# A change to a kernel

A Trainium2 kernel in Tile for eight cores. Each change is traced through the code before it is run; then its result is given, and at the end why.

## The inputs

From the reference program:

~~~python
D_MODEL = 2048
BATCH = 1
SEQ = 256
DEPTH = 2
GRID_W = 64
CTX_LEN = 256
HEAD_DIM = 128
NA_HEADS = 8
NA_WIDTH = NA_HEADS * HEAD_DIM
NA_KH_MAX = 8
NA_KW = 16
S5_WIDTH = 1024
S5_GROUP = 16
S5_GROUPS = S5_WIDTH // S5_GROUP
S5_STATE = 64
DT_MIN = 1e-3
DT_MAX = 1e-1
GQA_HEADS = 16
GQA_KV_HEADS = 4
GQA_WIDTH = GQA_HEADS * HEAD_DIM
GQA_KV_WIDTH = GQA_KV_HEADS * HEAD_DIM
ROPE_THETA = 10000.0
Q_BLOCK = 128
EVEN_IN = 4 * NA_WIDTH + 2 * S5_WIDTH
EVEN_OUT = NA_WIDTH + S5_WIDTH
ODD_IN = 2 * GQA_WIDTH + 2 * GQA_KV_WIDTH
DN_ALPHA = (2 * DEPTH) ** 0.25
DN_BETA = (8 * DEPTH) ** -0.25
LN_EPS = 1e-6
RMS_EPS = 1e-6
kernel_name = "hybrid_natten_s5_gqa_flow_backbone"
~~~

The reference program's inputs, by name, type and shape, before any split over the cores:

~~~text
x: bfloat16 [1, 256, 2048]
c: bfloat16 [1, 2048]
ctx: bfloat16 [1, 256, 2048]
c_ctx: bfloat16 [2048]
ada_w: bfloat16 [2, 2048, 6144]
ada_b: bfloat16 [2, 6144]
ln_g: bfloat16 [2, 2048]
ln_b: bfloat16 [2, 2048]
ev_w_in: bfloat16 [1, 2048, 6144]
ev_w_out: bfloat16 [1, 2048, 2048]
na_rpb: bfloat16 [1, 8, 15, 31]
s5_a_re: bfloat16 [1, 2, 64, 64]
s5_a_im: bfloat16 [1, 2, 64, 64]
s5_log_dt: bfloat16 [1, 2, 64]
s5_b_re: bfloat16 [1, 2, 64, 64, 16]
s5_b_im: bfloat16 [1, 2, 64, 64, 16]
s5_c_re: bfloat16 [1, 2, 64, 16, 64]
s5_c_im: bfloat16 [1, 2, 64, 16, 64]
s5_d: bfloat16 [1, 1024]
s5_glu_w: bfloat16 [1, 1024, 1024]
s5_glu_b: bfloat16 [1, 1024]
od_w_in: bfloat16 [1, 2048, 5120]
od_w_out: bfloat16 [1, 2048, 2048]
q_norm_g: bfloat16 [1, 128]
k_norm_g: bfloat16 [1, 128]
~~~

## The kernel

This version passes the check below. Parts that the changes do not touch are left out, as marked.

~~~python
import math
import numpy as np
import concourse.bass as bass
import concourse.tile as tile
from concourse import mybir
BF = mybir.dt.bfloat16
F16 = mybir.dt.float16
F32 = mybir.dt.float32
F32R = mybir.dt.float32r
ALU = mybir.AluOpType
ACT = mybir.ActivationFunctionType
AX = mybir.AxisListType
ALLC = ("core_a", "core_b", "hbm")
GROUPS = [list(range(8))]
MAGIC = 12582912.0
# ... lines 16 to 21 stand in the diff
        "od_w_out": (None, None, ALLC),
        "s5_glu_w": (None, None, ALLC),
        "s5_glu_b": (None, ALLC),
        "s5_d": (None, ALLC),
# ... lines 26 to 34 left out
def _consts():
# ... lines 36 to 39 left out
    mask = np.concatenate([mask[::-1], mask[::-1]], 0).copy()
# ... lines 41 to 52 left out
    rope = rope.reshape(2, 128, 2, 128).transpose(1, 0, 2, 3).copy()
    gm = np.zeros((128, 8), np.float32)
    for g in range(8):
        gm[16 * g:16 * g + 16, g] = 1.0
# ... lines 57 to 68 left out
    big[:, 209:217] = gm
# ... lines 70 to 76 left out
def kernel(tc, ins, outs):
    nc = tc.nc
    C = _consts()
    pid = nc.sync.partition_id()
    V, S, G, T = nc.vector, nc.scalar, nc.gpsimd, nc.tensor
    def dma(out, in_):
        return nc.sync.dma_start(out=out, in_=in_)
# ... lines 84 to 88 left out
    with tc.sbuf_pool(name="sb", bufs=1) as P, tc.psum_pool(name="ps", bufs=1) as PP, tc.manual_schedule(engines={ENG.PE, ENG.DVE, ENG.Activation, ENG.Pool, ENG.SP}):
        def pt(dt=BF):
            return PP.tile([128, 1024 if dt != F32 else 512], dt, name="pt", tag="pt", bufs=2)
        def pa():
            return PP.tile([128, 512], F32, name="pa", tag="pa", bufs=3)
        def pay():
            return PP.tile([128, 512], F32, name="pay", tag="pay", bufs=1)
# ... lines 96 to 98 left out
        def sm(shape, dt=F32, tg=None):
            _n[0] += 1
            nm = "sm" + str(_n[0])
            return P.tile(shape, dt, name=nm, tag=tg or nm)
        def tt(eng, o, a, b, op):
            eng.tensor_tensor(out=o, in0=a, in1=b, op=op)
        def hold(tile_ap, dep_ap):
            V.tensor_copy(tile_ap, dep_ap)
        xs = P.tile([128, 4, 256], BF, name="xs", tag="xs")
# ... lines 108 to 117 left out
        identf, kk, gm = cst[:, 0:128], cst[:, 128:209], cst[:, 209:217]
# ... lines 119 to 129 left out
        def load_ada(l, s, dep=None):
            t_ = P.tile([128, 16, 256], BF, name="aw", tag="ada", bufs=2)
            if dep is not None:
                hold(t_[0:1, 0, 0:1], dep)
            dma(t_[:], ins["ada_w"][l].rearrange("(p k) n -> p k n", p=128)[:, :, bass.ds(pid * 256 + s * 2048, 256)])
            return t_
# ... lines 136 to 152 left out
        wsec = dict(k=wkq[:, 0], q=wkq[:, 1], u=wuv[:, 0], v=wuv[:, 1], gb=wgg[:, 0], ga=wgg[:, 1])
# ... lines 154 to 170 left out
        identh = P.tile([128, 128], F16, name="identh")
# ... lines 172 to 197 left out
        def frac(eng, x, shape, tg=None):
            r_ = sm(shape, tg=tg)
            eng.tensor_scalar(out=r_[:], in0=x, scalar1=MAGIC, scalar2=MAGIC, op0=ALU.add, op1=ALU.subtract)
            tt(eng, x, x, r_[:], ALU.subtract)
        TP = 2 * math.pi * (1 - 2e-7)
        with multi([xall[:], m0g[:], m0h[:]], 3) as cx:
# ... lines 204 to 243 left out
            t1 = sm([128, 8])
# ... lines 245 to 258 left out
            for i in range(2):
                for d_ in range(2):
                    o_ = 256 * i + 128 * d_
# ... lines 262 to 271 left out
            def bcX(L, hf):
                l_ = L[:, 0:4, 7::-1] if hf == 0 else L[:, 4:8, 0:8]
# ... lines 274 to 278 left out
            CLr = P.tile([128, 8, 9, 16], F16, name="CLr", tag="CLr")
            CLi = P.tile([128, 8, 9, 16], F16, name="CLi")
# ... lines 281 to 306 left out
            def cmul(eng, orr, oi, ar, ai, br, bi, shape):
# ... lines 308 to 311 left out
                m2 = sm(shape)
# ... lines 313 to 317 left out
            fr_b = fre[:].unsqueeze(2).to_broadcast([128, 8, 16])
            fi_b = fim[:].unsqueeze(2).to_broadcast([128, 8, 16])
# ... lines 320 to 322 left out
            Xim = P.tile(s4s, F16, name="Xim", tag="Xim")
            def x_half(hf, eng=V):
                hs = slice(4 * hf, 4 * hf + 4)
                a_ = sm([128, 4, 8, 16], tg=("T2", "T4")[hf])[:]
                b_ = sm([128, 4, 8, 16], tg=("T3", "T5")[hf])[:]
                return [
                    lambda: tt(eng, a_, bcX(Lre, hf), bcB(bre, hf, 8), ALU.mult),
                    lambda: tt(eng, b_, bcX(Lim, hf), bcB(bim, hf, 8), ALU.mult),
                    lambda: tt(eng, Xre[:, hs], a_, b_, ALU.subtract),
                    lambda: tt(eng, a_, bcX(Lre, hf), bcB(bim, hf, 8), ALU.mult),
                    lambda: tt(eng, b_, bcX(Lim, hf), bcB(bre, hf, 8), ALU.mult),
                    lambda: tt(eng, Xim[:, hs], a_, b_, ALU.add),
                ]
            cT = P.tile([128, 2, 8, 16], F32, name="cT", tag="cT")
            for h in range(2):
                V.tensor_copy(cT[64 * h:64 * h + 64].rearrange("p i (d G) c -> p (i d) G c", d=2),
                              ptc[64 * h:64 * h + 64, 0:512].rearrange("p (z G h c) -> p h z G c", z=4, h=2, c=16)[:, h])
            cre, cim = cT[:, 0], cT[:, 1]
            bl = P.tile([128, 2, 8, 2, 16], F16, name="bl", tag="bl")
            G.memset(bl[:], 0.0)
            for ri, b_ in enumerate((bre, bim)):
                for h in range(2):
                    S.copy(bl[64 * h:64 * h + 64, ri, :, h, :], b_[64 * h:64 * h + 64])
            Xp = x_half(1, G)
# ... lines 347 to 352 left out
            hr = P.tile([128, 16, 512], F32R, name="hr", tag="A32")
            h16 = P.tile([128, 16, 512], F16, name="h16", tag="B16")
            xk = xall[:].rearrange("p R m f -> p (R m) f")
            def scale_x(eng, o_, k, ty):
                vi = 1 - ty
                sl = slice(256 * ty, 256 * ty + 256)
                if eng is S:
                    S.mul(o_[:, k, sl], xk[:, k, sl], sc0[:, k, vi:vi + 1])
                else:
                    eng.tensor_scalar_mul(o_[:, k, sl], xk[:, k, sl], sc0[:, k, vi:vi + 1])
            pu = pa()
            for k in range(16):
                for ty in range(2):
                    scale_x(S if (2 * k + ty) % 3 == 2 else V, h16, k, ty)
                T.matmul(pu[:], lhsT=wsec["u"][:, k, :], rhs=h16[:, k, :], start=(k == 0), stop=(k == 15))
            f8 = sm([128, 8])
            V.tensor_scalar(out=f8[:], in0=th[:], scalar1=8.0, scalar2=None, op0=ALU.mult)
            frac(V, f8[:], [128, 8])
# ... lines 371 to 380 stand in the diff
            red = ada_cols(0, 0, aw_sh0, mc0[:, 1])
            red()
            hh = send(cx, 2, m0h[:], mc0[:, 1].rearrange("p b c -> p (b c)"))
            for f_ in CLf[2:]:
# ... lines 385 to 393 left out
            pv = pa()
            def mm_v(k0, k1):
                for k in range(k0, k1):
                    T.matmul(pv[:], lhsT=wsec["v"][:, k, :], rhs=h16[:, k, :], start=(k == 0), stop=(k == 15))
            mm_v(0, 10)
            recv(cx, hh)
        load_w("ga")
        load_w("gb")
        bias = [P.tile([128, 4, 64], BF, name=f"bias{i}") for i in range(2)]
        rp = ins["na_rpb"][0, 0]
        for r in range(4):
            src = bass.AP(rp.tensor, rp.offset + (7 - r) * 31 + 15 - 63, [[1, 64], [31, 4], [1, 64]])
            dma(bias[r // 2][64 * (r % 2):64 * (r % 2) + 64], src)
        glu_w = P.tile([128, 8, 128], BF, name="glu_w")
        dma(cst[:, 217:672], dbig[:, 217:672])
        dma(glu_w[:], ins["s5_glu_w"][0].rearrange("(r p) n -> p r n", p=128))
        aw_gt0 = load_ada(0, 2)
# ... lines 411 to 413 left out
        for m in range(2):
            V.tensor_copy(shv[:, 0, :, m], m0hv[:, :, m])
            tt(V, shv[:, 1, :, m], m0hv[:, :, m], shv[:, 0, :, m], ALU.subtract)
        def sec_bias(s, mul=1.0, act=False):
            pb = psm()
            for k in range(16):
                T.matmul(pb[:, 0:4], lhsT=wsec[s][:, k, :], rhs=sh4[:, k, :], start=(k == 0), stop=(k == 15))
            b_ = sm([128, 2])
            if act:
                j_ = sm([128, 2])
                for v_ in range(2):
                    S.activation(j_[:], pb[:, v_:4:2], ACT.Identity, scale=mul, accum_out=b_[:, v_:v_ + 1])
                return b_
            V.tensor_reduce(out=b_[:], in_=pb[:, 0:4].rearrange("p (h v) -> p v h", h=2), axis=AX.X, op=ALU.add)
            if mul != 1.0:
                V.tensor_scalar_mul(b_[:], b_[:], mul)
            return b_
        uT = P.tile([128, 512], F32, name="uT", tag="uT")
        u16 = P.tile([128, 512], F16, name="u16", tag="u16")
        vT = P.tile([128, 512], F16, name="vT", tag="xs")
        bu = sec_bias("u")
# ... lines 435 to 437 left out
        V.tensor_scalar_mul(bud[:], bu[:], s5df[:])
        for ty in range(2):
            sl = slice(256 * ty, 256 * ty + 256)
            S.activation(u16[:, sl], pu[:, sl], ACT.Identity, bias=bu[:, 1 - ty:2 - ty])
# ... lines 442 to 448 stand in the diff
            for ri, X in enumerate((Xre, Xim)):
                for dG in range(4 * hf, 4 * hf + 4):
                    o_ = 512 * ri + 128 * (dG % 4)
                    T.transpose(ptx[:, o_:o_ + 128], X[:, dG].rearrange("p a b -> p (a b)"), identh[:])
            (S.copy if hf == 1 else V.tensor_copy)(Bc[:, :, 4 * hf:4 * hf + 4, :].rearrange("p r a b -> p r (a b)"), ptx[:].rearrange("p (r f) -> p r f", r=2))
        U1 = P.tile([64, 8, 8, 16], F16, name="U1", tag="CLb")
        p1 = pt(F16)
        uv = u16[:].rearrange("p (j t) -> p t j", t=8)
        for t_ in range(8):
            T.transpose(p1[0:64, 128 * t_:128 * t_ + 128], uv[:, t_, :], identh[:])
        V.tensor_copy(U1[:].rearrange("j g t c -> j t g c"), p1[0:64, :].rearrange("j (t g c) -> j t g c", t=8, g=8))
        bv = sec_bias("v")
        bc_half(1)
        for ty in range(2):
            sl = slice(256 * ty, 256 * ty + 256)
            S.activation(vT[:, sl], pv[:, sl], ACT.Identity, bias=bv[:, 1 - ty:2 - ty])
            S.activation(uT[:, sl], pu[:, sl], ACT.Identity, scale=s5df[:], bias=bud[:, 1 - ty:2 - ty])
        wrs = {}
        def cast_w(s):
            wrs[s] = []
            for kq in range(2):
                wr = P.tile([128, 8, 128], F32R, name="wr", tag="wr", bufs=2)
                (G.tensor_copy if s == "k" else S.copy)(wr[:], wsec[s][:, 8 * kq:8 * kq + 8, :])
# ... lines 472 to 476 left out
        U2r = P.tile([128, 8, 64], F16, name="U2r", tag="U2r")
        p2 = pt(F16)
        for g in range(8):
            T.transpose(p2[:, 64 * g:64 * g + 64], U1[:, g].rearrange("j t c -> j (t c)"), identh[0:64, 0:64])
# ... lines 481 to 487 stand in the diff
        for k in range(5, 8):
            scale_x(S, hr, k, 0)
            scale_x(S, hr, k, 1)
        for k in range(8, 16):
            scale_x(V, hr, k, 1)
            scale_x(S, hr, k, 0)
        vps = [pa(), pa()]
        for ri in range(2):
            for dG in range(8):
                for h in range(2):
# ... lines 498 to 505 stand in the diff
                T.matmul(pp[:], lhsT=wrs[s][k // 8][:, k % 8, :], rhs=hr[:, k, :], start=(k == 0), stop=(k == 15))
            return pp
        def taps_mm(d_):
            pk = psm()
            for Gi in range(4):
                dG = 4 * d_ + Gi
                for ri, CL in enumerate((CLr, CLi)):
                    T.matmul(pk[32 * Gi:32 * Gi + 32, 0:128], lhsT=bl[:, ri, dG].rearrange("p h c -> p (h c)"),
                             rhs=CL[:, dG, 0:8, :].rearrange("p k c -> p (k c)"), start=(ri == 0), stop=(ri == 1),
                             tile_position=(0, 32 * Gi))
# ... lines 516 to 640 stand in the diff
            d = na[qt]
            nk = 2 if qt < 2 else 4
            w_ = 128 * nk
            d["nk"], d["w"] = nk, w_
            ps = d["ps"] = pa()
            T.matmul(ps[:, 0:w_], lhsT=qT[:, 128 * qt:128 * qt + 128], rhs=kT[:, 0:w_], start=True, stop=(qt < 2))
            if qt >= 2:
# ... lines 648 to 654 stand in the diff
            d = na[qt]
            w_ = d["w"]
            ri = sm([128, 1])
            V.reciprocal(ri[:], d["sme"][:])
            pn = P.tile([128, 512], F16, name="pn", tag="pn", bufs=2)
            V.tensor_scalar_mul(pn[:, 0:w_], d["ex"][:, 0:w_], ri[:])
            ptt = pt(F16)
            for kt in range(d["nk"]):
                T.transpose(ptt[:, 128 * kt:128 * kt + 128], pn[:, 128 * kt:128 * kt + 128], identh[:])
            pT = d["pT"] = P.tile([128, 512], F16, name="pT", tag="pT", bufs=2)
            S.copy(pT[:, 0:w_], ptt[:, 0:w_])
        def na_o(qt):
            d = na[qt]
            po = psm()
# ... lines 669 to 674 stand in the diff
        axT = P.tile([128, 2, 512], F32, name="axT", tag="Bc")
# ... lines 676 to 711 stand in the diff
                T.matmul(pg[:], lhsT=glu_w[:, r, :], rhs=zball[:, r, :], start=(r == 0), stop=(r == 7))
            glubh = sm([128, 1])
            V.tensor_scalar_mul(glubh[:], glub[:], 0.5)
            zg = sm([128, 512], tg="T5")
            tt(V, zg[:], zb[:], sgb[:], ALU.mult)
            sg = sm([128, 512], tg="T4")
# ... lines 718 to 727 stand in the diff
            plr = pt()
            T.transpose(plr[:, 0:4], lnr[:, 0, :], identb[0:4, 0:4])
            V.tensor_copy(lnc[:].rearrange("p a b -> p (a b)"), plr[:, 0:4])
            r1 = ada_cols(1, 1, aw_sc1, sc1[:])
            r1()
            V.tensor_scalar_add(sc1[:], sc1[:], 1.0)
            for ab in range(2):
                tt(V, AB[:, ab], sc1[:], lnc[:, ab, :].unsqueeze(2).to_broadcast([128, 2, 2]), ALU.mult)
            recv(cx, ha)
            z16 = P.tile([128, 2, 512], F16, name="z16", tag="z16")
            za = P.tile([128, 2, 512], F16, name="za", tag="CLb")
            zsq = P.tile([128, 2, 512], BF, name="zsq", tag="Xre")
            pys = [pa(), pa()]
            for mt in range(2):
                for k in range(8):
                    T.matmul(pys[mt][:], lhsT=w_out[:, k, 128 * mt:128 * mt + 128], rhs=m0all[:, 0, k, :], start=(k == 0), stop=False)
            r2 = ada_cols(1, 0, aw_sh1, sh1[:])
            r2()
            tt(V, AB[:, 1], AB[:, 1], sh1[:], ALU.add)
# ... lines 747 to 752 left out
        cs = P.tile([8, 768], F32R, name="cs", tag="CLr")
        ab16 = P.tile([128, 16, 8], F16, name="ab16")
        with multi([zall[:], st0g[:]], 3) as cx:
            hzs = []
            for mt in range(2):
                for k in range(8, 16):
                    T.matmul(pys[mt][:], lhsT=w_out[:, k, 128 * mt:128 * mt + 128], rhs=m0all[:, 1, k - 8, :], start=False, stop=(k == 15))
                for ty in range(2):
                    sl = slice(256 * ty, 256 * ty + 256)
                    V.scalar_tensor_tensor(out=z16[:, mt, sl], in0=pys[mt][:, sl], scalar=gt0[:, mt, 1 - ty:2 - ty], in1=axT[:, mt, sl], op0=ALU.mult, op1=ALU.add)
                    V.tensor_scalar_mul(za[:, mt, sl], z16[:, mt, sl], AB[:, 0, mt, 1 - ty:2 - ty])
                hzs.append(send(cx, mt, zall[:, mt], za[:, mt, :]))
                S.activation(zsq[:, mt, :], z16[:, mt, :], ACT.Square)
            hold(w1g[0:1, 0, 0:1], z16[0:1, 1, 511:512])
            dma(w1g[:], odw[:, :, bass.ds(pid * 256 + 3072, 256)])
            aw_gt1 = load_ada(1, 2)
            dma(wo1, ins["od_w_out"][0].rearrange("(k p) n -> p k n", p=128))
            lnbc = P.tile([128, 4, 256], BF, name="lnbc", tag="qT")
            qkg = P.tile([128, 2, 128], BF, name="qkg")
            rope = P.tile([128, 512], F32, name="rope", tag="kT")
            drope = nc.inline_tensor(C["rope"].reshape(128, 512))
            dma2(rope[:], drope[:])
            dma2(qkg[:, 0, :], ins["q_norm_g"][0:1, :].to_broadcast([128, 128]))
            dma2(qkg[:, 1, :], ins["k_norm_g"][0:1, :].to_broadcast([128, 128]))
            for l in range(2):
                dma(lnbc[:, 2 * l, :], ins["ln_g"][l:l + 1, bass.ds(pid * 256, 256)].to_broadcast([128, 256]))
                dma(lnbc[:, 2 * l + 1, :], ins["ln_b"][l:l + 1, bass.ds(pid * 256, 256)].to_broadcast([128, 256]))
            abv = ab16[:].rearrange("p (R m) (v a h) -> p h R m v a", m=2, v=2, a=2)
            abg = ABg[:].rearrange("p R (a m v) -> p R m v a", a=2, m=2)
            for m in range(2):
# ... lines 783 to 788 stand in the diff
                    for mt in range(2):
                        T.matmul(pst[:, 2 * t_ + i:2 * t_ + i + 1], lhsT=src[:, mt, 128 * t_:128 * t_ + 128], rhs=on[:], start=(mt == 0), stop=(mt == 1))
            V.tensor_copy(st0[:], pst[:, 0:8])
            hs = send(cx, 2, st0g[:], st0[:])
            for i, w_ in enumerate((w1a, w1b)):
                pc = pt(F32)
                for k in range(16):
                    T.matmul(pc[0:8, 0:256], lhsT=ab16[:, k, :], rhs=w_[:, k, :], start=(k == 0), stop=(k == 15))
                S.copy(cs[:, 256 * i:256 * i + 256], pc[0:8, 0:256])
# ... lines 798 to 800 left out
        def ln_stats(stg, nt, eps):
            tot = sm([128, nt, 2])
            V.tensor_reduce(out=tot[:].rearrange("p a b -> p (a b)"), in_=stg.rearrange("p R f -> p f R"), axis=AX.X, op=ALU.add)
# ... lines 804 to 808 left out
            V.scalar_tensor_tensor(out=ve[:], in0=tot[:, :, 1], scalar=1.0 / 2048, in1=m2_[:], op0=ALU.mult, op1=ALU.subtract)
            V.tensor_scalar(out=ve[:], in0=ve[:], scalar1=0.0, scalar2=eps, op0=ALU.max, op1=ALU.add)
            rs = sm([128, nt])
            tt(G, rs[:], ve[:], nhalf[:, 0:nt], ALU.pow)
# ... lines 813 to 815 left out
        pX = [pa(), pa()]
        pC = [pa(), pay()]
        pG = [psm(), psm()]
        def mmX(x_, half):
            for k in korder[8 * half:8 * half + 8]:
                T.matmul(pX[x_][:, 0:256], lhsT=zk(k, 2 + x_), rhs=w1a[:, k, :], start=(k == 0), stop=False)
                T.matmul(pX[x_][:, 256:512], lhsT=zk(k, 2 + x_), rhs=w1b[:, k, :], start=False, stop=False)
            if half:
                T.matmul(pX[x_][:], lhsT=lw[:, 256 + 128 * x_:384 + 128 * x_], rhs=cs[:, 0:512], start=False, stop=True)
        def mmC(c_, half):
            for k in korder[8 * half:8 * half + 8]:
                T.matmul(pC[c_][:, 0:256], lhsT=zk(k, c_), rhs=w1a[:, k, :], start=(k == 0), stop=False)
            if half:
                T.matmul(pC[c_][:, 0:256], lhsT=lw[:, 128 * c_:128 * c_ + 128], rhs=cs[:, 0:256], start=False, stop=True)
        def mmG(hd, half):
            for k in korder[8 * half:8 * half + 8]:
                T.matmul(pG[hd][:, 0:256], lhsT=w1g[:, k, 128 * hd:128 * hd + 128], rhs=zall[:, k % 2, k // 2, 256:512], start=(k == 0), stop=False)
# ... lines 833 to 838 left out
        mu0, rs0, ve0 = ln_stats(st0g[:, :, 0:8], 4, 1e-6 * ZS * ZS)
# ... lines 840 to 843 left out
        for ty, o in ((0, 4), (1, 0)):
# ... lines 845 to 848 left out
        for t_ in range(4):
# ... lines 850 to 853 left out
        for t_ in range(2):
# ... lines 855 to 867 left out
        pc = pt(F32)
        for k in range(16):
            T.matmul(pc[0:8, 0:256], lhsT=ab16[:, k, :], rhs=w1g[:, k, :], start=(k == 0), stop=(k == 15))
        S.copy(cs[:, 512:768], pc[0:8, 0:256])
        mmG(0, 1)
        mmG(1, 1)
        rp_t = P.tile([128, 2, 2, 3, 128], F16, name="rp_t", tag="taps")
# ... lines 875 to 878 left out
        for hd, gi in ((0, 1), (1, 0), (2, 0)):
            for t_ in range(2):
                tt(G, rp_t[:, t_, 0, hd, :], rv[:, t_, 0, :], qkf[:, gi, :], ALU.mult)
                tt(G, rp_t[:, t_, 1, hd, 0:64], rv[:, t_, 1, 0:64], qkf[:, gi, 64:128], ALU.mult)
                tt(G, rp_t[:, t_, 1, hd, 64:128], rv[:, t_, 1, 64:128], qkf[:, gi, 0:64], ALU.mult)
        ga_ = sm([128, 256], tg="T3")
        ba_ = sm([128, 256], tg="T4")
        V.tensor_scalar_mul(ga_[:], lnbc[:, 0, :], ALPHA)
        V.tensor_scalar_mul(ba_[:], lnbc[:, 1, :], ALPHA)
        kn = P.tile([128, 4, 128], F16, name="kn", tag="m0b")
        qn = P.tile([128, 2, 2, 128], F16, name="qn", tag="m0a")
        v1 = P.tile([128, 4, 128], F16, name="v1")
        epv = sm([128, 4])
        V.tensor_scalar_mul(epv[:], ve0[:], 1e-6)
        junk = sm([128, 128], tg="T5")
        def rms(t_, pA, nh):
            msq = sm([128, 3])
            for hd in range(nh):
                o_ = 0 if hd == 0 else 128 + 128 * hd
                S.activation(junk[:], pA[:, o_:o_ + 128], ACT.Square, accum_out=msq[:, hd:hd + 1])
            cn = sm([128, 3])
            V.tensor_scalar(out=cn[:, 0:nh], in0=msq[:, 0:nh], scalar1=1.0 / 128, scalar2=epv[:, t_:t_ + 1], op0=ALU.mult, op1=ALU.add)
            tt(G, cn[:, 0:nh], cn[:, 0:nh], nhalf[:, 0:nh], ALU.pow)
            return cn
        for x_ in range(2):
            t_ = 2 + x_
            cn = rms(t_, pX[x_], 3)
            S.mul(v1[:, t_, :], pX[x_][:, 128:256], rs0[:, t_:t_ + 1])
            raw = sm([128, 3, 128], tg="T0")
            for hd in range(3):
                o_ = 0 if hd == 0 else 128 + 128 * hd
                V.tensor_scalar_mul(raw[:, hd, :], pX[x_][:, o_:o_ + 128], cn[:, hd:hd + 1])
            a1 = sm([128, 3, 128], tg="T1")
            a2 = sm([128, 3, 128], tg="T2")
            tt(V, a1[:], raw[:], rp_t[:, x_, 0], ALU.mult)
            tt(V, a2[:].rearrange("p h (s d) -> p h s d", s=2), raw[:].rearrange("p h (s d) -> p h s d", s=2)[:, :, ::-1, :],
               rp_t[:, x_, 1].rearrange("p h (s d) -> p h s d", s=2), ALU.mult)
            tt(V, kn[:, t_, :], a1[:, 0, :], a2[:, 0, :], ALU.add)
            tt(V, qn[:, x_], a1[:, 1:3, :], a2[:, 1:3, :], ALU.add)
        for c_ in range(2):
# ... lines 919 to 924 stand in the diff
            tt(V, gs[:], pG[hd][:, 0:256], rsbc[:], ALU.mult)
            tg = sm([128, 256], tg="gate_gb")
            S.activation(tg[:], gs[:], ACT.Tanh, scale=0.5)
            V.tensor_scalar(out=tg[:], in0=tg[:], scalar1=0.5 * MS, scalar2=0.5 * MS, op0=ALU.mult, op1=ALU.add)
            tt(V, sg1[:, hd, :], tg[:], gs[:], ALU.mult)
        kT1 = P.tile([128, 512], F16, name="kT1", tag="vt")
        qT1 = P.tile([128, 512], F16, name="qT1", tag="u16")
        pkt = pt(F16)
        pqt = pt(F16)
        for t_ in (2, 3, 0, 1):
            T.transpose(pkt[:, 128 * t_:128 * t_ + 128], kn[:, t_, :], identh[:])
        V.tensor_copy(kT1[:], pkt[:, 0:512])
        for x_ in range(2):
            for hd in range(2):
                o_ = 256 * x_ + 128 * hd
                T.transpose(pqt[:, o_:o_ + 128], qn[:, x_, hd, :], identh[:])
        S.copy(qT1[:], pqt[:, 0:512])
        m1T = P.tile([128, 2, 2, 128], F16, name="m1T", tag="zb16")
        m1all = P.tile([128, 2, 8, 256], F16, name="m1all", tag="B16")
        st1g = P.tile([128, 8, 4], F32, name="st1g")
        fall = P.tile([128, 2, 8, 256], BF, name="fall", tag="C16")
        with multi([m1all[:], st1g[:], fall[:]], 5) as cx:
# ... lines 947 to 949 left out
            def at_s(i):
                x_, hd = i // 2, i % 2
                ps = pa()
# ... lines 953 to 957 left out
                S.activation(pe[:], ps[:], ACT.Exp, bias=nmx[:], accum_out=sme[:])
                at[i] = [pe, sme]
            def at_t(i):
                pe, sme = at[i]
                ri = sm([128, 1])
                V.reciprocal(ri[:], sme[:])
                pn = P.tile([128, 512], F16, name="pn", tag="pn", bufs=2)
                V.tensor_scalar_mul(pn[:], pe[:], ri[:])
                ptt = pt(F16)
                for kt in range(4):
                    T.transpose(ptt[:, 128 * kt:128 * kt + 128], pn[:, 128 * kt:128 * kt + 128], identh[:])
                pT = P.tile([128, 512], F16, name="pT", tag="pT", bufs=2)
                S.copy(pT[:], ptt[:, 0:512])
                at[i].append(pT)
            def at_o(i):
                x_, hd = i // 2, i % 2
                po = psm()
                for kt in range(4):
                    T.matmul(po[:, 0:128], lhsT=v1[:, kt, :], rhs=at[i][2][:, 128 * kt:128 * kt + 128], start=(kt == 0), stop=(kt == 3))
                tt(V, m1T[:, x_, hd, :], po[:, 0:128], sg1[:, hd, 128 * x_:128 * x_ + 128], ALU.mult)
                if hd == 1:
                    h1s.append(send(cx, x_, m1all[:, x_], m1T[:, x_].rearrange("p h c -> p (h c)")))
# ... lines 980 to 984 left out
            at_o(0)
            at_s(3)
            at_o(1)
            at_t(2)
# ... lines 989 to 994 stand in the diff
            T.matmul(pr[0:4, 0:256], lhsT=one4[:], rhs=adab[:, 1, 2, :], start=False, stop=True)
            V.tensor_copy(rg1[:], pr[0:4, 0:256])
            pgt = psm()
            T.matmul(pgt[:, 0:256], lhsT=sel[:, 2:130], rhs=rg1[:], start=True, stop=True)
            gtb = P.tile([128, 256], F32, name="gtb")
            V.tensor_scalar_mul(gtb[:], pgt[:, 0:256], 1.0 / MS)
            x1a = P.tile([128, 2, 256], F32, name="x1a", tag="Xim")
            px1 = pt(F16)
            for t_ in range(2):
                for mt in range(2):
                    T.transpose(px1[:, 256 * t_ + 128 * mt:256 * t_ + 128 * mt + 128], z16[:, mt, 256 + 128 * t_:384 + 128 * t_], identh[:])
            for t_ in range(2):
# ... lines 1007 to 1012 stand in the diff
                recv(cx, h1s[t_])
                py = pa()
                for k in range(16):
                    T.matmul(py[:, 0:256], lhsT=m1all[:, t_, k // 2, 128 * (k % 2):128 * (k % 2) + 128], rhs=wo1[:, k, :], start=(k == 0), stop=(k == 15))
                yg = sm([128, 256], tg="T0")
                tt(V, yg[:], py[:, 0:256], gtb[:], ALU.mult)
# ... lines 1019 to 1024 stand in the diff
            hf_ = []
            for t_ in range(2):
                    f_ = sm([128, 256], tg="T2")
                    V.tensor_scalar(out=f_[:], in0=z1[:, t_, :], scalar1=mu1[:, t_:t_ + 1], scalar2=rs1[:, t_:t_ + 1], op0=ALU.subtract, op1=ALU.mult)
                    tt(V, f_[:], f_[:], lnbc[:, 2, :], ALU.mult)
                    tt(V, fin[:, t_, :], f_[:], lnbc[:, 3, :], ALU.add)
# ... lines 1031 to 1033 left out
        for t_ in range(2):
            dma(outs[0][0, 128 * t_:128 * t_ + 128, :].rearrange("p (R c) -> p R c", R=8), fall[:, t_])
~~~

## The check

Each version is built for the chip and then run in the instruction-level simulator with its race detector on. The run must end, and the outputs must be finite and agree with the reference within bounds. A version can fail by a data race, a semaphore race, a deadlock, NaN or inf, wrong values, a read of memory that it has not written, or a refusal by the build. The simulator fills memory that was never written with NaN and refuses most reads of bytes that still belong to an earlier tile. Tile gives a tile its slot at its first write; tiles of one tag take their slots in the order in which the code first writes them, while other ready work may be reordered; a deadlock over slots is found when the kernel is built.

## Change 1, to the kernel above

~~~diff
--- before.py
+++ after.py
@@ -16,6 +16,8 @@
 ALPHA = 4.0 ** 0.25
 ZS = 2.0 ** -8
 MS = 2.0 ** -6
+def tap(name, ap):
+    pass
 def input_shard_spec():
     return {
         "ev_w_out": (None, None, ALLC),
@@ -371,10 +373,10 @@
             phs = sm([128, 8, 64], tg="T0")
             tt(V, phs[:], f8[:].unsqueeze(2).to_broadcast([128, 8, 64]), kk[:, 17:81].unsqueeze(1).to_broadcast([128, 8, 64]), ALU.mult)
             frac(V, phs[:], [128, 8, 64], "T1")
-            sS = sm([128, 8, 64], tg="gate_gb")
-            cS = sm([128, 8, 64], tg="gate_ga")
-            S.activation(sS[:], phs[:], ACT.Sin, scale=TP)
-            S.activation(cS[:], phs[:], ACT.Sin, scale=TP / 2)
+            rot = P.tile([128, 2, 512], F16, name="rot", tag="gate_gb")
+            cSr = sm([128, 8, 64], tg="gate_ga")
+            S.activation(rot[:, 0, :], phs[:].rearrange("p a b -> p (a b)"), ACT.Sin, scale=TP)
+            S.activation(cSr[:], phs[:], ACT.Sin, scale=TP / 2)
             CLf = cl_half(0)
             for f_ in CLf[0:2]:
                 f_()
@@ -442,7 +444,7 @@
         mm_v(10, 16)
         for f_ in x0f[3:]:
             f_()
-        V.scalar_tensor_tensor(out=cS[:], in0=cS[:], scalar=-2.0, in1=cS[:], op0=ALU.mult, op1=ALU.mult)
+        V.scalar_tensor_tensor(out=cSr[:], in0=cSr[:], scalar=-2.0, in1=cSr[:], op0=ALU.mult, op1=ALU.mult)
         Bc = P.tile([128, 2, 8, 128], F16, name="Bc", tag="Bc")
         def bc_half(hf):
             ptx = pt(F16)
@@ -481,7 +483,7 @@
         V.tensor_copy(U2[:].rearrange("p a b -> p (a b)"), p2[:, 0:512])
         S.copy(U2r[:].rearrange("p g (s j) -> p g s j", s=2), p2[:, 0:512].rearrange("p (g s j) -> p g s j", g=8, s=2)[:, :, :, ::-1])
         bc_half(0)
-        V.tensor_scalar_add(cS[:], cS[:], 1.0)
+        V.tensor_scalar_add(rot[:, 1, :], cSr[:].rearrange("p a b -> p (a b)"), 1.0)
         rho = sm([128, 8, 64], tg="rho")
         V.tensor_copy(rho[:], mgk[:, :, 8:9].to_broadcast([128, 8, 64]))
         V.memset(rho[:, :, 0:1], 0.0)
@@ -498,8 +500,43 @@
                     g = 2 * (dG % 4) + h
                     T.matmul(vps[ri][64 * h:64 * h + 64, 64 * dG:64 * dG + 64], lhsT=Bc[:, ri, dG, 64 * h:64 * h + 64],
                              rhs=(U2 if dG < 4 else U2r)[:, g, :], start=True, stop=True, tile_position=(0, 64 * h))
-        kT = P.tile([128, 512], F32, name="kT", tag="kT")
-        qT = P.tile([128, 512], F32, name="qT", tag="qT")
+        sh3 = [128, 512]
+        sSf, cSf = rot[:, 0, :], rot[:, 1, :]
+        vr = sm(sh3, tg="T0")
+        vi_ = sm(sh3, tg="T1")
+        m1 = sm(sh3, tg="T2")
+        m2 = sm(sh3, tg="T3")
+        tt(V, vr[:], vps[0][:], cSf, ALU.mult)
+        tt(V, m1[:], vps[1][:], sSf, ALU.mult)
+        tt(V, vr[:], vr[:], m1[:], ALU.add)
+        tt(V, vi_[:], vps[1][:], cSf, ALU.mult)
+        tt(V, m2[:], vps[0][:], sSf, ALU.mult)
+        tt(V, vi_[:], vi_[:], m2[:], ALU.subtract)
+        rhf = rho[:].rearrange("p a b -> p (a b)")
+        sr = sm(sh3, F16, tg="T4")
+        si = sm(sh3, F16, tg="T5")
+        V.tensor_tensor_scan(out=sr[:], data0=rhf, data1=vr[:], initial=0.0, op0=ALU.mult, op1=ALU.add)
+        V.tensor_tensor_scan(out=si[:], data0=rhf, data1=vi_[:], initial=0.0, op0=ALU.mult, op1=ALU.add)
+        Sre = P.tile([128, 8, 66], F16, name="Sre")
+        Sim = P.tile([128, 8, 66], F16, name="Sim")
+        G.memset(Sre[:, :, 1:2], 0.0)
+        G.memset(Sim[:, :, 1:2], 0.0)
+        n1 = sm(sh3, F16, tg="T0")
+        n2 = sm(sh3, F16, tg="T2")
+        n3 = sm(sh3, F16, tg="T1")
+        n4 = sm(sh3, F16, tg="T3")
+        v3 = lambda a: a[:].rearrange("p (a b) -> p a b", a=8)
+        tt(V, n1[:], sr[:], cSf, ALU.mult)
+        tt(V, n2[:], si[:], sSf, ALU.mult)
+        tt(V, Sre[:, :, 2:66], v3(n1), v3(n2), ALU.subtract)
+        tt(V, n3[:], sr[:], sSf, ALU.mult)
+        tt(V, n4[:], si[:], cSf, ALU.mult)
+        tt(V, Sim[:, :, 2:66], v3(n3), v3(n4), ALU.add)
+        Sb = P.tile([128, 2, 4, 64], F16, name="Sb", tag="cT")
+        for ri, S_ in enumerate((Sre, Sim)):
+            V.tensor_copy(Sb[:, ri].rearrange("p a (s j) -> p a s j", s=2), S_[:, 4:8, 1:65].rearrange("p a (s j) -> p a s j", s=2)[:, :, :, ::-1])
+        kT = P.tile([128, 512], F32R, name="kT", tag="kT")
+        qT = P.tile([128, 512], F32R, name="qT", tag="qT")
         def proj_kq(s):
             pp = pa()
             for k in range(16):
@@ -516,125 +553,71 @@
             kc = sm([128, 8, 16])
             S.copy(kc[:].rearrange("p a b -> p (a b)"), pk[:, 0:128])
             return kc
+        def gate_bias(s):
+            b_ = sec_bias(s, act=True)
+            hb_ = sm([128, 2])
+            S.mul(hb_[:], b_[:], 0.5)
+            return b_, hb_
+        def gate_mm(s, pg, k0, k1):
+            for k in range(k0, k1):
+                T.matmul(pg[:], lhsT=wsec[s][:, k, :], rhs=h16[:, k, :], start=(k == 0), stop=(k == 15))
+        def gate_act(s, pg, bb):
+            th_ = sm([128, 512], tg="T0")
+            for ty in range(2):
+                sl = slice(256 * ty, 256 * ty + 256)
+                S.activation(th_[:, sl], pg[:, sl], ACT.Tanh, scale=0.5, bias=bb[1][:, 1 - ty:2 - ty])
+            return th_
+        def gate_fin(s, pg, bb, th_, scale):
+            o_ = P.tile([128, 512], F32, name="gate_" + s, tag="gate_" + s)
+            V.tensor_scalar(out=th_[:], in0=th_[:], scalar1=0.5 * scale, scalar2=0.5 * scale, op0=ALU.mult, op1=ALU.add)
+            for ty in range(2):
+                sl = slice(256 * ty, 256 * ty + 256)
+                V.scalar_tensor_tensor(out=o_[:, sl], in0=pg[:, sl], scalar=bb[0][:, 1 - ty:2 - ty], in1=th_[:, sl], op0=ALU.add, op1=ALU.mult)
+            return o_
         taps = P.tile([128, 2, 8, 8, 16], F16, name="taps", tag="taps")
+        vt = P.tile([128, 4, 128], F16, name="vt", tag="vt")
+        pvt = pt(F16)
+        for t_ in range(4):
+            T.transpose(pvt[:, 128 * t_:128 * t_ + 128], vT[:, 128 * t_:128 * t_ + 128], identh[:])
+        V.tensor_copy(vt[:].rearrange("p a b -> p (a b)"), pvt[:, 0:512])
         bk = sec_bias("k", act=True)
         kc0 = taps_mm(0)
         pk_ = proj_kq("k")
+        kc1 = taps_mm(1)
         for ty in range(2):
             sl = slice(256 * ty, 256 * ty + 256)
             S.activation(kT[:, sl], pk_[:, sl], ACT.Identity, bias=bk[:, 1 - ty:2 - ty])
         cast_w("q")
-        bq = sec_bias("q", 128.0 ** -0.5, act=True)
-        kc1 = taps_mm(1)
+        for g in range(8):
+            S.mul(taps[:, 1, :, g, :], kc1[:], gm[:, g:g + 1])
+        bga = gate_bias("ga")
+        pga = pa()
+        gate_mm("ga", pga, 0, 16)
         CLb = P.tile([128, 2, 4, 8, 16], F16, name="CLb", tag="CLb")
         for ri, CL in enumerate((CLr, CLi)):
             G.tensor_copy(CLb[:, ri], CL[:, 4:8, 1:9, :][:, :, ::-1, :])
+        tt(G, taps[:, 0], kc0[:].unsqueeze(2).to_broadcast([128, 8, 8, 16]),
+           gm.unsqueeze(1).unsqueeze(3).to_broadcast([128, 8, 8, 16]), ALU.mult)
         flipb = P.tile([128, 128], BF, name="flipb")
         G.tensor_copy(flipb[:], flipf)
         for i in range(2):
             tt(G, bias[i][:], bias[i][:], maskf.unsqueeze(1).to_broadcast([128, 4, 64]), ALU.add)
-        tt(G, taps[:, 0], kc0[:].unsqueeze(2).to_broadcast([128, 8, 8, 16]),
-           gm.unsqueeze(1).unsqueeze(3).to_broadcast([128, 8, 8, 16]), ALU.mult)
-        for g in range(8):
-            S.mul(taps[:, 1, :, g, :], kc1[:], gm[:, g:g + 1])
+        bq = sec_bias("q", 128.0 ** -0.5, act=True)
         pq_ = proj_kq("q")
+        tga = gate_act("ga", pga, bga)
         for ty in range(2):
             sl = slice(256 * ty, 256 * ty + 256)
             S.activation(qT[:, sl], pq_[:, sl], ACT.Identity, bias=bq[:, 1 - ty:2 - ty], scale=128.0 ** -0.5)
-        sh3 = [128, 512]
-        sSf, cSf = sS[:].rearrange("p a b -> p (a b)"), cS[:].rearrange("p a b -> p (a b)")
-        vr = sm(sh3, tg="T0")
-        vi_ = sm(sh3, tg="T1")
-        m1 = sm(sh3, tg="T2")
-        m2 = sm(sh3, tg="T3")
-        tt(V, vr[:], vps[0][:], cSf, ALU.mult)
-        tt(V, m1[:], vps[1][:], sSf, ALU.mult)
-        tt(V, vr[:], vr[:], m1[:], ALU.add)
-        tt(V, vi_[:], vps[1][:], cSf, ALU.mult)
-        tt(V, m2[:], vps[0][:], sSf, ALU.mult)
-        tt(V, vi_[:], vi_[:], m2[:], ALU.subtract)
-        rhf = rho[:].rearrange("p a b -> p (a b)")
-        sr = sm(sh3, tg="T4")
-        si = sm(sh3, tg="T5")
-        V.tensor_tensor_scan(out=sr[:], data0=rhf, data1=vr[:], initial=0.0, op0=ALU.mult, op1=ALU.add)
-        V.tensor_tensor_scan(out=si[:], data0=rhf, data1=vi_[:], initial=0.0, op0=ALU.mult, op1=ALU.add)
-        Sre = P.tile([128, 8, 65], F16, name="Sre")
-        Sim = P.tile([128, 8, 65], F16, name="Sim")
-        G.memset(Sre[:, :, 0:1], 0.0)
-        G.memset(Sim[:, :, 0:1], 0.0)
-        n1 = sm(sh3, tg="T0")
-        n2 = sm(sh3, tg="T2")
-        n3 = sm(sh3, tg="T1")
-        n4 = sm(sh3, tg="T3")
-        v3 = lambda a: a[:].rearrange("p (a b) -> p a b", a=8)
-        tt(V, n1[:], sr[:], cSf, ALU.mult)
-        tt(V, n2[:], si[:], sSf, ALU.mult)
-        tt(V, Sre[:, :, 1:65], v3(n1), v3(n2), ALU.subtract)
-        tt(V, n3[:], sr[:], sSf, ALU.mult)
-        tt(V, n4[:], si[:], cSf, ALU.mult)
-        tt(V, Sim[:, :, 1:65], v3(n3), v3(n4), ALU.add)
-        Sb = P.tile([128, 2, 4, 64], F16, name="Sb", tag="cT")
-        for ri, S_ in enumerate((Sre, Sim)):
-            V.tensor_copy(Sb[:, ri].rearrange("p a (s j) -> p a s j", s=2), S_[:, 4:8, 0:64].rearrange("p a (s j) -> p a s j", s=2)[:, :, :, ::-1])
-        yps = pay()
-        yv = yps[:].rearrange("p (j t) -> p j t", t=8)
-        uv2 = u16[:].rearrange("p (j t) -> p j t", t=8)
-        for tau in range(8):
-            for d_ in range(2):
-                lt = taps[:, d_, tau].rearrange("p g c -> p (g c)")
-                if tau == 0:
-                    T.matmul(yps[:], lhsT=lt, rhs=u16[:], start=(d_ == 0), stop=False)
-                elif d_ == 0:
-                    T.matmul(yv[:, :, tau:8], lhsT=lt, rhs=uv2[:, :, 0:8 - tau], start=False, stop=False)
-                else:
-                    T.matmul(yv[:, :, 0:8 - tau], lhsT=lt, rhs=uv2[:, :, tau:8], start=False, stop=False)
-        Ysb = P.tile([64, 8, 8, 16], F16, name="Ysb", tag="Xim")
-        pys = []
-        for h in range(2):
-            py = pa()
-            rows = slice(64 * h, 64 * h + 64)
-            for Gi in range(4):
-                ops = [(Sre[rows, Gi, 0:64], CLr[rows, Gi, 1:9, :]), (Sim[rows, Gi, 0:64], CLi[rows, Gi, 1:9, :]),
-                       (Sb[rows, 0, Gi, :], CLb[rows, 0, Gi]), (Sb[rows, 1, Gi, :], CLb[rows, 1, Gi])]
-                for i, (l_, r_) in enumerate(ops):
-                    T.matmul(py[0:64, 128 * Gi:128 * Gi + 128], lhsT=l_, rhs=r_.rearrange("p k c -> p (k c)"), start=(i == 0), stop=(i == 3), tile_position=(64 * h, 0))
-            yd = Ysb[:].rearrange("j t (G h) c -> h j t G c", h=2)[h].rearrange("j t G c -> j G t c")
-            (V.tensor_copy if h == 0 else S.copy)(yd, py[0:64, :].rearrange("j (g t c) -> j g t c", g=4, t=8))
-        for t_ in range(8):
-            T.matmul(yv[:, :, t_], lhsT=Ysb[:, t_].rearrange("j g c -> j (g c)"), rhs=identh[0:64, 0:64], start=False, stop=(t_ == 7))
-        ysb = P.tile([128, 512], F32, name="ysb", tag="T5")
-        tt(V, ysb[:], uT[:], yps[:], ALU.add)
-        zb = P.tile([128, 512], F32, name="zb", tag="rho")
-        zb16 = P.tile([128, 512], F16, name="zb16", tag="zb16")
-        S.activation(zb[:], ysb[:], ACT.Gelu_apprx_tanh)
-        V.tensor_copy(zb16[:], zb[:])
-        zball = P.tile([128, 8, 512], F16, name="zball", tag="W8b")
-        m0a = P.tile([128, 512], F16, name="m0a", tag="m0a")
-        m0b = P.tile([128, 512], F16, name="m0b", tag="m0b")
-        m0all = P.tile([128, 2, 8, 512], F16, name="m0all", tag="C16")
-        vt = P.tile([128, 4, 128], F16, name="vt", tag="vt")
-        def proj_v():
-            pvt = pt(F16)
-            for t_ in range(4):
-                T.transpose(pvt[:, 128 * t_:128 * t_ + 128], vT[:, 128 * t_:128 * t_ + 128], identh[:])
-            V.tensor_copy(vt[:].rearrange("p a b -> p (a b)"), pvt[:, 0:512])
-        def gate(s, scale):
-            b_ = sec_bias(s, act=True)
-            hb_ = sm([128, 2])
-            V.tensor_scalar_mul(hb_[:], b_[:], 0.5)
-            pg = pa()
-            for k in range(16):
-                T.matmul(pg[:], lhsT=wsec[s][:, k, :], rhs=h16[:, k, :], start=(k == 0), stop=(k == 15))
-            th_ = sm([128, 512], tg="T0")
-            o_ = P.tile([128, 512], F32, name="gate_" + s, tag="gate_" + s)
-            for ty in range(2):
-                sl = slice(256 * ty, 256 * ty + 256)
-                S.activation(th_[:, sl], pg[:, sl], ACT.Tanh, scale=0.5, bias=hb_[:, 1 - ty:2 - ty])
-            V.tensor_scalar(out=th_[:], in0=th_[:], scalar1=0.5 * scale, scalar2=0.5 * scale, op0=ALU.mult, op1=ALU.add)
-            for ty in range(2):
-                sl = slice(256 * ty, 256 * ty + 256)
-                V.scalar_tensor_tensor(out=o_[:, sl], in0=pg[:, sl], scalar=b_[:, 1 - ty:2 - ty], in1=th_[:, sl], op0=ALU.add, op1=ALU.mult)
-            return o_
+        late = P.tile([128, 4, 16, 256], BF, name="late", tag="A32")
+        w_out, wo1, w1b = late[:, 0], late[:, 1], late[:, 2]
+        odw = ins["od_w_in"][0].rearrange("(k p) n -> p k n", p=128)
+        kvp = pid // 2
+        aw_sc1 = load_ada(1, 1)
+        w1a = P.tile([128, 16, 256], BF, name="w1a", tag="W8a")
+        w1g = P.tile([128, 16, 256], BF, name="w1g", tag="W8c")
+        dma(w1a[:, :, 0:128], odw[:, :, bass.ds(kvp * 128 + 2048, 128)])
+        dma(w1a[:, :, 128:256], odw[:, :, bass.ds(kvp * 128 + 2560, 128)])
+        dma(w_out, ins["ev_w_out"][0].rearrange("(k p) n -> p k n", p=128))
         na = [dict() for _ in range(4)]
         oT = P.tile([128, 512], F32, name="oT", tag="T3")
         def na_s(qt):
@@ -648,7 +631,7 @@
                 T.matmul(ps[:, 256:512], lhsT=flipb[:], rhs=bias[qt - 2][:].rearrange("p a b -> p (a b)"), start=False, stop=True)
             nmx = sm([128, 1])
             V.tensor_reduce(out=nmx[:], in_=ps[:, 0:w_], axis=AX.X, op=ALU.max, negate=True)
-            ex = d["ex"] = P.tile([128, 512], F32, name="ex", tag=("T1", "T2")[qt % 2])
+            ex = d["ex"] = P.tile([128, 512], F16, name="ex", tag=("T1", "T2", "T4", "xs")[qt])
             sme = d["sme"] = sm([128, 1])
             S.activation(ex[:, 0:w_], ps[:, 0:w_], ACT.Exp, bias=nmx[:], accum_out=sme[:])
         def na_t(qt):
@@ -669,6 +652,49 @@
             for kt in range(d["nk"]):
                 T.matmul(po[:, 0:128], lhsT=vt[:, kt, :], rhs=d["pT"][:, 128 * kt:128 * kt + 128], start=(kt == 0), stop=(kt == d["nk"] - 1))
             V.tensor_copy(oT[:, 128 * qt:128 * qt + 128], po[:, 0:128])
+        sga = gate_fin("ga", pga, bga, tga, ZS)
+        yps = pay()
+        yv = yps[:].rearrange("p (j t) -> p j t", t=8)
+        uv2 = u16[:].rearrange("p (j t) -> p j t", t=8)
+        def tau_mm(t0, t1):
+            for tau in range(t0, t1):
+                for d_ in range(2):
+                    lt = taps[:, d_, tau].rearrange("p g c -> p (g c)")
+                    if tau == 0:
+                        T.matmul(yps[:], lhsT=lt, rhs=u16[:], start=(d_ == 0), stop=False)
+                    elif d_ == 0:
+                        T.matmul(yv[:, :, tau:8], lhsT=lt, rhs=uv2[:, :, 0:8 - tau], start=False, stop=False)
+                    else:
+                        T.matmul(yv[:, :, 0:8 - tau], lhsT=lt, rhs=uv2[:, :, tau:8], start=False, stop=False)
+        Ysb = P.tile([64, 8, 8, 16], F16, name="Ysb", tag="Xim")
+        for h in range(2):
+            py = pa()
+            rows = slice(64 * h, 64 * h + 64)
+            for Gi in range(4):
+                ops = [(Sre[rows, Gi, 1:65], CLr[rows, Gi, 1:9, :]), (Sim[rows, Gi, 1:65], CLi[rows, Gi, 1:9, :]),
+                       (Sb[rows, 0, Gi, :], CLb[rows, 0, Gi]), (Sb[rows, 1, Gi, :], CLb[rows, 1, Gi])]
+                for i, (l_, r_) in enumerate(ops):
+                    T.matmul(py[0:64, 128 * Gi:128 * Gi + 128], lhsT=l_, rhs=r_.rearrange("p k c -> p (k c)"), start=(i == 0), stop=(i == 3), tile_position=(64 * h, 0))
+            yd = Ysb[:].rearrange("j t (G h) c -> h j t G c", h=2)[h].rearrange("j t G c -> j G t c")
+            (V.tensor_copy if h == 0 else S.copy)(yd, py[0:64, :].rearrange("j (g t c) -> j g t c", g=4, t=8))
+        na_s(0)
+        tau_mm(0, 3)
+        na_s(1)
+        na_s(2)
+        tau_mm(3, 8)
+        for t_ in range(8):
+            T.matmul(yv[:, :, t_], lhsT=Ysb[:, t_].rearrange("j g c -> j (g c)"), rhs=identh[0:64, 0:64], start=False, stop=(t_ == 7))
+        ysb = P.tile([128, 512], F32, name="ysb", tag="T5")
+        tt(V, ysb[:], uT[:], yps[:], ALU.add)
+        pass
+        zb = P.tile([128, 512], F32, name="zb", tag="rho")
+        zb16 = P.tile([128, 512], F16, name="zb16", tag="zb16")
+        S.activation(zb[:], ysb[:], ACT.Gelu_apprx_tanh)
+        V.tensor_copy(zb16[:], zb[:])
+        zball = P.tile([128, 8, 512], F16, name="zball", tag="W8b")
+        m0a = P.tile([128, 512], F16, name="m0a", tag="m0a")
+        m0b = P.tile([128, 512], F16, name="m0b", tag="m0b")
+        m0all = P.tile([128, 2, 8, 512], F16, name="m0all", tag="C16")
         AB = P.tile([128, 2, 2, 2], F32, name="AB")
         ABg = P.tile([128, 8, 8], F32, name="ABg")
         gt0 = P.tile([128, 2, 2], F32, name="gt0")
@@ -676,36 +702,31 @@
         lnc = P.tile([128, 2, 2], F32, name="lnc")
         sc1 = P.tile([128, 2, 2], F32, name="sc1")
         sh1 = P.tile([128, 2, 2], F32, name="sh1")
-        late = P.tile([128, 2, 16, 256], BF, name="late", tag="A32")
-        w_out, wo1 = late[:, 0], late[:, 1]
         with multi([zball[:], m0all[:], ABg[:]], 4) as cx:
             hz = send(cx, 0, zball[:], zb16[:])
-            hold(w_out[0:1, 0, 0:1], zb16[0:1, 0:1])
-            dma(w_out, ins["ev_w_out"][0].rearrange("(k p) n -> p k n", p=128))
-            aw_sc1 = load_ada(1, 1)
-            for qt in range(3):
-                na_s(qt)
+            hold(w1b[0:1, 0, 0:1], zb16[0:1, 0:1])
+            dma(w1b, odw[:, :, bass.ds(pid * 256, 256)])
+            bgb = gate_bias("gb")
+            pgb = pga
             na_t(0)
+            na_s(3)
             na_t(1)
-            proj_v()
-            na_s(3)
+            pgb = pa()
+            gate_mm("gb", pgb, 0, 4)
             na_o(0)
             na_t(2)
             na_o(1)
+            gate_mm("gb", pgb, 4, 8)
             na_t(3)
             na_o(2)
+            gate_mm("gb", pgb, 8, 12)
             na_o(3)
-            sga = gate("ga", ZS)
             tt(V, m0a[:], oT[:], sga[:], ALU.mult)
             ha = send(cx, 1, m0all[:, 0], m0a[:])
-            w1a = P.tile([128, 16, 256], BF, name="w1a", tag="W8a")
-            w1b = P.tile([128, 16, 256], BF, name="w1b", tag="W8b")
-            w1g = P.tile([128, 16, 256], BF, name="w1g", tag="W8c")
-            odw = ins["od_w_in"][0].rearrange("(k p) n -> p k n", p=128)
-            kvp = pid // 2
-            aw_sh1 = load_ada(1, 0, m0a[0:1, 0:1])
-            dma(w1a[:, :, 0:128], odw[:, :, bass.ds(kvp * 128 + 2048, 128)])
-            sgb = gate("gb", ZS)
+            gate_mm("gb", pgb, 12, 16)
+            tgb = gate_act("gb", pgb, bgb)
+            sgb = gate_fin("gb", pgb, bgb, tgb, ZS)
+            pass
             recv(cx, hz)
             pg = pa()
             for r in range(8):
@@ -718,10 +739,9 @@
             S.activation(sg[:], pg[:], ACT.Tanh, scale=0.5, bias=glubh[:])
             V.tensor_scalar(out=sg[:], in0=sg[:], scalar1=0.5, scalar2=0.5, op0=ALU.mult, op1=ALU.add)
             tt(V, m0b[:], zg[:], sg[:], ALU.mult)
+            pass
             hb = send(cx, 2, m0all[:, 1], m0b[:])
-            hold(w1a[0:1, 0, 128:129], m0b[0:1, 0:1])
-            dma(w1a[:, :, 128:256], odw[:, :, bass.ds(kvp * 128 + 2560, 128)])
-            dma(w1b[:], odw[:, :, bass.ds(pid * 256, 256)])
+            aw_sh1 = load_ada(1, 0, m0b[0:1, 0:1])
             r0 = ada_cols(0, 2, aw_gt0, gt0[:])
             r0()
             S.mul(axT[:].rearrange("p a b -> p (a b)"), xown[:].rearrange("p a b -> p (a b)"), ALPHA * ZS)
@@ -783,6 +803,7 @@
                 for v_ in range(2):
                     V.tensor_copy(abv[:, 0, :, m, v_], abg[:, :, m, v_])
                     tt(V, abv[:, 1, :, m, v_], abg[:, :, m, v_], abv[:, 0, :, m, v_], ALU.subtract)
+            pass
             pst = psm()
             for t_ in range(4):
                 for i, (src, on) in enumerate(((z16, onesh), (zsq, onesb))):
@@ -919,6 +940,9 @@
             cn = rms(c_, pC[c_], 1)
             V.scalar_tensor_tensor(out=kn[:, c_, :], in0=pC[c_][:, 0:128], scalar=cn[:, 0:1], in1=qkf[:, 1, :], op0=ALU.mult, op1=ALU.mult)
             S.mul(v1[:, c_, :], pC[c_][:, 128:256], rs0[:, c_:c_ + 1])
+        pass
+        pass
+        pass
         sg1 = P.tile([128, 2, 256], F32, name="sg1", tag="uT")
         for hd in range(2):
             gs = sm([128, 256], tg="gate_ga")
@@ -989,6 +1013,7 @@
             at_t(3)
             at_o(2)
             at_o(3)
+            pass
             pr = psm()
             for k in range(16):
                 T.matmul(pr[0:4, 0:256], lhsT=s4[:, k, :], rhs=aw_gt1[:, k, :], start=(k == 0), stop=False)
@@ -1007,6 +1032,7 @@
                 V.tensor_scalar(out=x1a[:, t_, :], in0=px1[:, 256 * t_:256 * t_ + 256], scalar1=mu0[:, 2 + t_:3 + t_], scalar2=rs0[:, 2 + t_:3 + t_], op0=ALU.subtract, op1=ALU.mult)
                 tt(G, x1a[:, t_, :], x1a[:, t_, :], ga_[:], ALU.mult)
                 tt(G, x1a[:, t_, :], x1a[:, t_, :], ba_[:], ALU.add)
+            pass
             z1 = P.tile([128, 2, 256], F32, name="z1", tag="Xre")
             st1 = P.tile([128, 4], F32, name="st1")
             for t_ in range(2):
@@ -1019,6 +1045,7 @@
                 V.scalar_tensor_tensor(out=z1[:, t_, :], in0=yg[:], scalar=1.0, in1=x1a[:, t_, :], op0=ALU.mult, op1=ALU.add, accum_out=st1[:, 2 * t_:2 * t_ + 1])
                 junk2 = sm([128, 256], tg="T1")
                 S.activation(junk2[:], z1[:, t_, :], ACT.Square, accum_out=st1[:, 2 * t_ + 1:2 * t_ + 2])
+            pass
             recv(cx, send(cx, 2, st1g[:], st1[:]))
             mu1, rs1, _ = ln_stats(st1g[:], 2, 1e-6)
             fin = P.tile([128, 2, 256], BF, name="fin", tag="cT")
~~~

### Trace

1. Hunks in order.
   - `tap` stub added. `sS`/`cS` become `rot` [128,2,512] F16 (tag gate_gb) plus `cSr` F32 (tag gate_ga).
   - The scan block (T0 to T5, rho, cT) moves ahead of the k and q projections; `sr`, `si` and `n1`..`n4` become F16; `Sre`/`Sim` grow to 66 columns.
   - `kT`/`qT` become F32R. `gate` splits into bias, matmul, act and fin parts. `vt` moves up.
   - `late` becomes [128,4,16,256] BF (tag A32) and now holds `w1b`. The `w1a` and `w_out` loads move up.
   - `ex` becomes F16 on tags T1, T2, T4, xs. Taps matmuls are interleaved with `na_s`; gb matmuls with `na_t`/`na_o`.
   - `aw_sh1` now waits on `m0b`. The remaining hunks add `pass` lines.

2. `rot` contents. The size is 2·512·2 = 2048 bytes, equal to the gate_gb tile of 512 F32. Sine goes to `rot[:, 0, :]`. `cSr` holds sin(half angle), then -2·sin², then `V.tensor_scalar_add(rot[:, 1, :], ..., 1.0)` gives the cosine. Both halves are written before `tt(V, vr[:], vps[0][:], cSf, ...)`. The VectorE products read one PSUM operand and one SBUF operand each, within the Trainium skill's limit of one PSUM tensor input on the PSUM page. Contents and operands agree.

3. State indices. The old code wrote 1:65 and read 0:64; the new code zeroes 1:2, writes 2:66 and reads 1:65, in both the `Sb` copy and the `ops` list. For block Gi=0, position 1 is zero and positions 2 to 64 hold scan results 0 to 62, as before. Column 0 is unwritten; does anything read it? Every printed read starts at 1, so no NaN comes from it.

4. F16 scan. Is the narrower output a numeric fault? `rho[:, :, 0:1]` is zero, so each 64-step segment restarts, and the inputs `vr`, `vi_` remain F32. The VectorE page gives FP32 compute internally. `Sre`/`Sim` were already F16 and hold a rotation of the same states, so range is comparable. Rounding adds roughly 5e-4 relative per product. The Trainium skill does not say whether a builder check objects to a narrow scan output; this remains a small risk.

5. Tags T0 to T5 in first-write order.
   - T0: phs, vr, n1, th_ of ga, th_ of gb. `n1` is last read by the `Sre` subtract; `gate_fin("ga")` ends the first th_ before gb's.
   - T1: vi_, n3, ex0. T2: m1, n2, ex1.
   - T3: m2, n4, oT.
   - T4: sr, ex2, sg; ex2 is last read in `na_t(2)`, ahead of sg.
   - T5: si, ysb, zg; the gelu reads ysb earlier.
   - ex3 on xs follows vT, whose final read is the transposes into `pvt`, now printed well before. No later tile needs a reader placed after it.

6. `Sb` on tag cT moves up. Could the moved region contain a reader of `cT`? The code it now precedes is `proj_kq`, `taps_mm` (`bl`, `CLr`, `CLi`), casts, gates and `CLb`; none names `cT`, `cre` or `cim`. Its first write waits only for older reads.

7. PSUM pa, three slots: pu, pv, vps0, then vps1 after pv's `vT` read. `pk_` takes pu's slot, `pga` vps1's, `pq_` vps0's. VectorE finishes the vps products before any later VectorE work, and they need no later TensorE result. `py` h=0 takes `pk_`'s slot; h=1 and the first `ps` take those of `pq_` and `pga`. `gate_fin("ga")` comes before the Ysb copy in VectorE order and needs `pga`, `tga` and the bias pair `bga`. The next `ps` tiles wait on the two Ysb copies, then an exp. `pgb = pga` touches nothing; `pgb = pa()` replaces it before `gate_mm`. `pgb` plus `ps` of qt=3, later `pgb` plus `pg`, need at most two slots.

8. PSUM accumulation. `yps` sits alone in the pay bank; tau=0, d_=0 starts it over all 512 columns. `na_s(1)` and `na_s(2)` between `tau_mm(0, 3)` and `tau_mm(3, 8)` write pa banks. The PSUM page clears bits only in the bank written, so the partial sums stand. The gb group, split 0-4, 4-8, 8-12, 12-16, starts at k=0 and stops at k=15 in its own bank.

9. Queue cycles. ScalarE order is: bk, kc0, kc1, kT, cast q, taps mul, ga bias, bq, tga, qT, Ysb copy, exps. TensorE order is: bk, taps 0, k projection, taps 1, ga bias, ga matmul, bq, q projection, py, scores. kT needs the k projection; the q cast's `wr` slots need it too; the q projection needs the cast. Each wait points to earlier work. GpSimd's `taps[:, 0]` needs kc0, copied early. `vt` needs vT, written before `cast_w`.

10. `late` is 4·16·256·2 = 32768 bytes; `hr` is 16·512·4 = 32768, so the slot does not grow. `dma(w_out, ...)` stands after `proj_kq("q")`, the last printed reader of `hr`. `w1b = late[:, 2]` has its hold and DMA before `pc` and `mmX` read it, and it is disjoint from `w_out` and `wo1`. `w1a` on W8a stands after the last k, q, u and v weight reads; gb weights are still live, but the old code wrote W8a ahead of `gate("gb")` too, placing `wgg` elsewhere. `w1g` is first written by its later hold.

11. ada, two buffers. `aw_sh1`'s hold on VectorE can wait for `aw_gt0`, read by the following `ada_cols(0, 2, ...)`. Does VectorE block what frees it? The body of `ada_cols` is left out. The old code also put this hold ahead of that read, and earlier still; the move leaves fewer instructions between. TensorE's `pg` work ahead of it feeds `m0b`, already consumed by then. No new cycle is printed.

12. F32R. The score matmul takes `qT` and `kT`, both F32R and written as such by ScalarE; the bias matmul into the same group is BF on both sides. Widths are 256 and 512, within one bank. `hr` is already F32R, so the added rounding is of an accepted kind. F16 `ex` is at most 1, with its sum still in F32 `sme`.

13. Exchanges. Send slots 0, 1, 2 and the printed receives keep their order, and zball and m0all keep their tags; internals of `multi` are left out. No printed wait or increment changes.

14. Weighing: no certain fault is found. The riskiest new access is `w1b` and `w_out` landing on `hr`'s bytes, closed by the loads following `pq_ = proj_kq("q")`. Residual risks are the F16 scan and the ada hold. The forecast is that the version passes.

Verdict before the run: it passes the check (chance of passing: 82 in 100).

### Result

The version passed the check.

## Why change 1 passed

A near version was refused by the build:

~~~text
ValueError: Not enough space for pool "sb" with 211.46875 kb per partition, max_allocated=0 in MemoryType.SB. There was 207.8740234375 kb per partition left
Pool allocated at kernel.py:91
~~~

From that version to this one (the hunks that bear on the fault; 10 others are left out):

~~~diff
--- before.py
+++ after.py
@@ -374,5 +374,5 @@
             tt(V, phs[:], f8[:].unsqueeze(2).to_broadcast([128, 8, 64]), kk[:, 17:81].unsqueeze(1).to_broadcast([128, 8, 64]), ALU.mult)
             frac(V, phs[:], [128, 8, 64], "T1")
-            rot = P.tile([128, 2, 512], F32, name="rot")
+            rot = P.tile([128, 2, 512], F16, name="rot", tag="gate_gb")
             cSr = sm([128, 8, 64], tg="gate_ga")
             S.activation(rot[:, 0, :], phs[:].rearrange("p a b -> p (a b)"), ACT.Sin, scale=TP)
~~~

The place most likely to break was SBUF space. The near version wrote `rot = P.tile([128, 2, 512], F32, name="rot")`: 2·512·4 = 4096 bytes per partition in a slot of its own. The build wanted 211.46875 kb with 207.8740234375 kb left, about 3.595 kb too many.

This version writes `rot = P.tile([128, 2, 512], F16, name="rot", tag="gate_gb")`. That is 2·512·2 = 2048 bytes, exactly the slot that the F32 [128, 512] gate tile of that tag needs anyway. Removing 4 kb gives 207.46875 kb, which fits with about 0.405 kb over, provided that the ten hunks left out change no slot. Either half alone falls short: F16 untagged, or F32 under the tag, would each still add 2 kb, 209.46875 kb (both not run).

Sharing is safe because the last reads of `rot` are the `n1` to `n4` products, while `gate_fin("gb", pgb, bgb, tgb, ZS)` writes the tag's next tile much later. The rule that a tag's slot takes the size of its largest tile is Tile's; the limit comes from the message. That the halved precision of sine and cosine stays within bounds is shown by the pass.

On a chip. No chip run of this version is shown, and a pass in the simulator leaves that open.

The trace in hindsight. The forecast was right. Step 2 came nearest the deciding line, "equal to the gate_gb tile of 512 F32", which recounts to 2048 bytes, but it went on to contents and never formed a pool total; by the count above the fit leaves about 0.405 kb. Step 14 therefore named the `hr` bytes as the main risk, which step 10 does close: `dma(w_out, ...)` stands after `proj_kq("q")`, the last reader of `hr`.



The pass settles step 4's doubt about the F16 scan, in both the build and the values, and step 11's about the `ada` hold, a matter of slots that the build decides. Step 11 rested on the left-out `ada_cols`, step 13 on the left-out `multi`, and step 10's placement of `wgg` was inferred.

To carry over. When a change adds a table to a nearly full SBUF pool, count its bytes per partition and check whether it fits inside an existing tag's slot without enlarging it. Then check that its last read comes before that tag's next tile is written.
